# Scheduling of attention against the projection, pooling and gate matmuls, with weight-chunk buffering for the first q/k group

A Trainium2 kernel in Tile, reviewed for correctness before it was run.

## The reference

~~~python
import math
import jax, jax.numpy as jnp
from jax import lax
import numpy as np
D_MODEL = 2048
BATCH = 1
SEQ = 256
DEPTH = 1
CTX_LEN = 256
GRID_W = 64
ATTN_HEADS = 8
ATTN_HEAD_DIM = 64
ATTN_VALUE_DIM = 2 * ATTN_HEAD_DIM
ATTN_WIDTH = ATTN_HEADS * ATTN_VALUE_DIM
QK_WIDTH = 2 * ATTN_HEADS * ATTN_HEAD_DIM
ROPE_THETA = 10000.0
Q_BLOCK = 128
POOL_WINDOWS = (2, 4, 8, 16)
POOL_GROUPS = len(POOL_WINDOWS)
POOL_WIDTH = D_MODEL // 2
POOL_GROUP_DIM = POOL_WIDTH // POOL_GROUPS
N_BRANCHES = 2
D_FF = 4 * D_MODEL
EPS = 1e-6
Q_OFF = 0
K_OFF = Q_OFF + QK_WIDTH
V_OFF = K_OFF + QK_WIDTH
P_OFF = V_OFF + ATTN_WIDTH
G_OFF = P_OFF + POOL_WIDTH
IN_WIDTH = G_OFF + N_BRANCHES * D_MODEL
kernel_name = "hybrid_diffattn_pool_dit_layer"
def rmsnorm(x, w):
    xf = x.astype(jnp.float32)
    y = xf * lax.rsqrt(jnp.mean(xf * xf, axis=-1, keepdims=True) + EPS)
    return (y * w.astype(jnp.float32)).astype(x.dtype)
def modulate(x, w, shift, scale):
    return rmsnorm(x, w) * (1 + scale) + shift
def split_qk(t):
    B, L, _ = t.shape
    return t.reshape(B, L, 2 * ATTN_HEADS, ATTN_HEAD_DIM).transpose(0, 2, 1, 3)
def split_v(t):
    B, L, _ = t.shape
    return t.reshape(B, L, ATTN_HEADS, ATTN_VALUE_DIM).transpose(0, 2, 1, 3)
def axial_rope(x, row, col):
    half = x.shape[-1] // 2
    inv_freq = ROPE_THETA ** (-jnp.arange(0, half, 2, dtype=jnp.float32) / half)
    def rot(xa, pos):
        ang = pos.astype(jnp.float32)[:, None] * inv_freq[None, :]
        cos, sin = jnp.cos(ang), jnp.sin(ang)
        x1, x2 = xa[..., : half // 2], xa[..., half // 2:]
        return jnp.concatenate([x1 * cos - x2 * sin, x1 * sin + x2 * cos], axis=-1)
    xf = x.astype(jnp.float32)
    out = jnp.concatenate([rot(xf[..., :half], row), rot(xf[..., half:], col)], axis=-1)
    return out.astype(x.dtype)
def diff_attention(q, k, v, lam):
    B, _, Lq, dh = q.shape
    Lk = k.shape[2]
    nblk = Lq // Q_BLOCK
    qb = q.reshape(B, 2 * ATTN_HEADS, nblk, Q_BLOCK, dh).transpose(2, 0, 1, 3, 4)
    scale = dh ** -0.5
    def block(qi):
        s = jnp.einsum('bhqd,bhkd->bhqk', qi, k, preferred_element_type=jnp.float32) * scale
        p = jax.nn.softmax(s, axis=-1).reshape(B, ATTN_HEADS, 2, Q_BLOCK, Lk)
        a = (p[:, :, 0] - lam * p[:, :, 1]).astype(v.dtype)
        return jnp.einsum('bhqk,bhkd->bqhd', a, v)
    o = lax.map(block, qb)
    return o.transpose(1, 0, 2, 3, 4).reshape(B, Lq, ATTN_HEADS, ATTN_VALUE_DIM)
def multiscale_pool(u, pool_w, pool_scale):
    B, L, _ = u.shape
    uf = u.astype(jnp.float32)
    cs = jnp.pad(jnp.cumsum(uf, axis=1), ((0, 0), (1, 0), (0, 0)))
    t = jnp.arange(L)
    outs = []
    for g, w in enumerate(POOL_WINDOWS):
        sl = slice(g * POOL_GROUP_DIM, (g + 1) * POOL_GROUP_DIM)
        lo = jnp.clip(t - w // 2, 0, L)
        hi = jnp.clip(t + w - w // 2, 0, L)
        csg = cs[..., sl]
        mean = (csg[:, hi] - csg[:, lo]) / (hi - lo).astype(jnp.float32)[None, :, None]
        outs.append(mean - uf[..., sl])
    d = jnp.stack(outs, axis=2).astype(u.dtype)
    y = jnp.einsum('blgc,gcd->blgd', d, pool_w).reshape(B, L, POOL_WIDTH)
    return y * pool_scale
def token_mixer(q, k_all, v_all, pool_in, gate_logits, lam, lam_init, subln_w,
                pool_w, pool_scale, w_a_up, w_b_up, w_o):
    B, L = pool_in.shape[:2]
    heads = diff_attention(q, k_all, v_all, lam)
    heads = rmsnorm(heads, subln_w) * (1.0 - lam_init)
    y_a = heads.reshape(B, L, ATTN_WIDTH) @ w_a_up
    y_b = multiscale_pool(pool_in, pool_w, pool_scale) @ w_b_up
    g = jax.nn.sigmoid(gate_logits.astype(jnp.float32)).astype(y_a.dtype)
    g_a, g_b = g[..., :D_MODEL], g[..., D_MODEL:]
    return (g_a * y_a + g_b * y_b) @ w_o
def sq_relu_mlp(h, w1, w2):
    return jnp.square(jax.nn.relu(h @ w1)) @ w2
def setup_inputs(seed: int = 0) -> dict:
    key = jax.random.key(seed)
    ks = jax.random.split(key, 24)
    f32 = jnp.float32
    def nrm(k, shape, scale):
        return jax.random.normal(k, shape, f32) * scale
    return {
        "x": nrm(ks[0], (BATCH, SEQ, D_MODEL), 1.0),
        "c": nrm(ks[1], (BATCH, D_MODEL), 1.0),
        "ctx": nrm(ks[2], (BATCH, CTX_LEN, D_MODEL), 1.0),
        "c_ctx": nrm(ks[3], (D_MODEL,), 1.0),
        "w_mod": nrm(ks[4], (DEPTH, D_MODEL, 6 * D_MODEL), D_MODEL ** -0.5),
        "b_mod": nrm(ks[5], (DEPTH, 6 * D_MODEL), 0.02),
        "norm_attn_w": 1.0 + nrm(ks[6], (DEPTH, D_MODEL), 0.1),
        "w_in": nrm(ks[7], (DEPTH, D_MODEL, IN_WIDTH), D_MODEL ** -0.5),
        "q_norm_w": 1.0 + nrm(ks[8], (DEPTH, ATTN_HEAD_DIM), 0.1),
        "k_norm_w": 1.0 + nrm(ks[9], (DEPTH, ATTN_HEAD_DIM), 0.1),
        "lambda_q1": nrm(ks[10], (DEPTH, ATTN_HEAD_DIM), 0.1),
        "lambda_k1": nrm(ks[11], (DEPTH, ATTN_HEAD_DIM), 0.1),
        "lambda_q2": nrm(ks[12], (DEPTH, ATTN_HEAD_DIM), 0.1),
        "lambda_k2": nrm(ks[13], (DEPTH, ATTN_HEAD_DIM), 0.1),
        "subln_w": 1.0 + nrm(ks[14], (DEPTH, ATTN_VALUE_DIM), 0.1),
        "pool_w": nrm(ks[15], (DEPTH, POOL_GROUPS, POOL_GROUP_DIM, POOL_GROUP_DIM), POOL_GROUP_DIM ** -0.5),
        "pool_scale": 1.0 + nrm(ks[16], (DEPTH, POOL_WIDTH), 0.1),
        "w_a_up": nrm(ks[17], (DEPTH, ATTN_WIDTH, D_MODEL), ATTN_WIDTH ** -0.5),
        "w_b_up": nrm(ks[18], (DEPTH, POOL_WIDTH, D_MODEL), POOL_WIDTH ** -0.5),
        "w_o": nrm(ks[19], (DEPTH, D_MODEL, D_MODEL), D_MODEL ** -0.5),
        "norm_mlp_w": 1.0 + nrm(ks[20], (DEPTH, D_MODEL), 0.1),
        "w_ff1": nrm(ks[21], (DEPTH, D_MODEL, D_FF), D_MODEL ** -0.5),
        "w_ff2": nrm(ks[22], (DEPTH, D_FF, D_MODEL), D_FF ** -0.5),
    }
def reference(x, c, ctx, c_ctx, w_mod, b_mod, norm_attn_w, w_in, q_norm_w, k_norm_w,
              lambda_q1, lambda_k1, lambda_q2, lambda_k2, subln_w, pool_w, pool_scale,
              w_a_up, w_b_up, w_o, norm_mlp_w, w_ff1, w_ff2):
    L = x.shape[1]
    rows = L // GRID_W
    row = jnp.repeat(jnp.arange(rows), GRID_W)
    col = jnp.tile(jnp.arange(GRID_W), rows)
    x_ctx = ctx
    for l in range(DEPTH):
        last = l == DEPTH - 1
        lam_init = 0.8 - 0.6 * math.exp(-0.3 * l)
        lam = (jnp.exp(jnp.sum(lambda_q1[l].astype(jnp.float32) * lambda_k1[l].astype(jnp.float32)))
               - jnp.exp(jnp.sum(lambda_q2[l].astype(jnp.float32) * lambda_k2[l].astype(jnp.float32)))
               + lam_init)
        mod = (jax.nn.silu(c) @ w_mod[l] + b_mod[l])[:, None, :]
        sa, ca, ga, sm, cm, gm = jnp.split(mod, 6, axis=-1)
        mod_c = jax.nn.silu(c_ctx) @ w_mod[l] + b_mod[l]
        sa_c, ca_c, ga_c, sm_c, cm_c, gm_c = jnp.split(mod_c, 6, axis=-1)
        h_c = modulate(x_ctx, norm_attn_w[l], sa_c, ca_c)
        if last:
            p_c_kv = h_c @ w_in[l][:, K_OFF:P_OFF]
        else:
            p_c = h_c @ w_in[l]
            p_c_kv = p_c[..., K_OFF:P_OFF]
        k_c = rmsnorm(split_qk(p_c_kv[..., :QK_WIDTH]), k_norm_w[l])
        v_c = split_v(p_c_kv[..., QK_WIDTH:])
        h = modulate(x, norm_attn_w[l], sa, ca)
        p = h @ w_in[l]
        q = axial_rope(rmsnorm(split_qk(p[..., Q_OFF:K_OFF]), q_norm_w[l]), row, col)
        k = axial_rope(rmsnorm(split_qk(p[..., K_OFF:V_OFF]), k_norm_w[l]), row, col)
        v = split_v(p[..., V_OFF:P_OFF])
        k_all = jnp.concatenate([k, k_c], axis=2)
        v_all = jnp.concatenate([v, v_c], axis=2)
        mix = token_mixer(q, k_all, v_all, p[..., P_OFF:G_OFF], p[..., G_OFF:], lam, lam_init,
                          subln_w[l], pool_w[l], pool_scale[l], w_a_up[l], w_b_up[l], w_o[l])
        x = x + ga * mix
        x = x + gm * sq_relu_mlp(modulate(x, norm_mlp_w[l], sm, cm), w_ff1[l], w_ff2[l])
        if not last:
            q_c = rmsnorm(split_qk(p_c[..., Q_OFF:K_OFF]), q_norm_w[l])
            mix_c = token_mixer(q_c, k_c, v_c, p_c[..., P_OFF:G_OFF], p_c[..., G_OFF:], lam, lam_init,
                                subln_w[l], pool_w[l], pool_scale[l], w_a_up[l], w_b_up[l], w_o[l])
            x_ctx = x_ctx + ga_c * mix_c
            x_ctx = x_ctx + gm_c * sq_relu_mlp(modulate(x_ctx, norm_mlp_w[l], sm_c, cm_c),
                                               w_ff1[l], w_ff2[l])
    return x
_drawn_inputs = setup_inputs
def setup_inputs(seed=0):
    import zlib
    import numpy as np
    out = dict(_drawn_inputs(seed))
    spreads = {}
    factors = {'q_norm_w': 4.508,
     'k_norm_w': 3.719,
     'lambda_q1': 200.0,
     'lambda_q2': 158.096,
     'lambda_k2': 8.0}
    for name, (base, spread) in spreads.items():
        noise = np.random.default_rng([zlib.crc32(name.encode()), seed]).standard_normal(out[name].shape)
        drawn = base * np.exp(spread * noise) if base else spread * noise
        out[name] = __import__('jax').numpy.asarray(drawn.astype(out[name].dtype))
    for name, factor in factors.items():
        out[name] = (out[name] * factor).astype(out[name].dtype)
    return out
~~~

## The kernel before

This version read memory that it had not written, or went out of bounds:

~~~text
RuntimeError: Attempt to read data for sbuf tensor kT_1696 (id: 304) accessed memory that's potentially conflicting with
  - xT_64 (line 49, id: 8)
~~~

~~~python
import math
from functools import partial
from contextlib import ExitStack, nullcontext
import numpy as np
import concourse.bass as bass
import concourse.tile as tile
from concourse import mybir
from concourse._compat import with_exitstack
F32 = mybir.dt.float32
F32R = mybir.dt.float32r
AF = mybir.ActivationFunctionType
ALU = mybir.AluOpType
AX = mybir.AxisListType
P = 128
D = 2048
KT = D // P
T = 256
NH = 8
EPS = 1e-6
LAM0 = 0.8 - 0.6 * math.exp(0.0)
SQ_MAX = 3.39e38
SUM_MAX = 3.385e38
WINDOWS = (2, 4, 8, 16)
PRM = {}
_o = 0
for _n, _w in (("ident", 128), ("c", 16), ("cc", 16), ("bsa", 16), ("bca", 16), ("nw", 16),
               ("pscale", 8), ("subln", 1), ("edge", 60)):
    PRM[_n] = (_o, _o + _w)
    _o += _w
PRM_W = _o
PRQ = {}
_o = 0
for _n, _w in (("cos", 128), ("sin", 128), ("wq", 64), ("wk", 64), ("lq1", 64), ("lk1", 64),
               ("lq2", 64), ("lk2", 64)):
    PRQ[_n] = (_o, _o + _w)
    _o += _w
PRQ_W = _o
@with_exitstack
def layer(ctx: ExitStack, tc, a, out):
    nc = tc.nc
    pool = ctx.enter_context(tc.tile_pool(name="sb", bufs=1))
    psum = ctx.enter_context(tc.tile_pool(name="ps", bufs=8, space=bass.MemoryType.PSUM))
    act, vec, pe, gp = nc.scalar, nc.vector, nc.tensor, nc.gpsimd
    def bank(name):
        return psum.tile([P, 512], F32, tag="ps", name=name)
    def work(name, shape=None, dt=F32):
        return pool.tile(shape or [P, 512], dt, tag="w2", name=name, bufs=7)
    def s16(name, shape, dt=F32):
        return pool.tile(shape, dt, tag="s16", name=name, bufs=7)
    def s8(name, shape, dt=F32):
        return pool.tile(shape, dt, tag="s8", name=name, bufs=2)
    def small(name, n):
        return pool.tile([P, n], F32, tag="sm", name=name, bufs=12)
    def pairtile(name):
        return s16(name, [P, 2, 8, T], F32R)
    pin = tc.keep_in_program_order
    late = [None]
    credit = [0.0]
    waiting = []
    def later(n, fn):
        waiting.append([n, fn])
    def tick():
        for w in waiting:
            w[0] -= 1
        while waiting:
            due = [w for w in waiting if w[0] <= 0]
            if not due:
                break
            waiting.remove(due[0])
            due[0][1]()
    def flush():
        while waiting:
            waiting.pop(0)[1]()
    def raw_chunk(src, n=1024):
        raw = pool.tile([P, n], F32, tag="raw", name="raw", bufs=5)
        nc.sync.dma_start(raw, src)
        return raw
    stream = []
    def plan(name, *idx, rate=0.0):
        stream.append(((name,) + idx, rate))
    for m in range(9):
        for i in range(8 if m < 8 else 0):
            plan("w_ca" if i < 4 else "w_sa", m, i % 4)
            if i == 0 and m > 1:
                plan("w_q", 0, m - 2)
            if i == 2 and m > 0:
                plan("w_k", 0, m - 1)
        if m == 0:
            for i in range(4):
                plan("cT", i)
    for n, ch in (("w_q", 6), ("w_k", 7), ("w_q", 7)):
        plan(n, 0, ch)
    for n, g, rate in (("w_v", 0, 0.75), ("w_q", 1, 1.0), ("w_k", 1, 1.0), ("w_v", 1, 0.0)):
        for ch in range(8):
            plan(n, g, ch, rate=rate)
    for g in range(4):
        for i in range(4):
            plan("w_p", 2 * g + i // 2, i % 2, rate=0.0)
        if g > 0:
            plan("pool_w", g - 1)
    for fp in range(8):
        for n in ("w_ga_in", "w_gb_in"):
            for i in range(4):
                plan(n, 2 * fp + i // 2, i % 2, rate=0.64)
            if fp == 0 and n == "w_ga_in":
                plan("pool_w", 3)
        for n in ("w_b", "w_a"):
            for i in range(2):
                plan(n, 2 * fp + i, 0, rate=0.64)
    for g in range(4):
        for ch in range(8):
            plan("w_o", g, ch, rate=0.6 if g < 3 else 0.0)
            if g == 0:
                plan("x", ch // 4, ch % 4)
    for b in range(9):
        for k in range(KT if b < 8 else 0):
            plan("w_ff1", b, k, rate=0.25 if b or k > 3 else 0.0)
        for g in range(4 if b > 0 else 0):
            for ch in range(4):
                plan("w_ff2", b - 1, g, ch, rate=0.25)
    AHEAD = 2
    x1s = []
    first = []
    def x1_tile():
        if not x1s:
            x1s.append(s16("x1", [P, 2, D]))
        return x1s[0]
    loaded = []
    done = [0]
    def load_next():
        key, rate = stream[len(loaded)]
        src = a[key[0]]
        for i in key[1:]:
            src = src[i]
        if key[0] in ("cT", "x"):
            dst = cT[:, 4 * key[1]:4 * key[1] + 4, :] if key[0] == "cT" else x1_tile()[:, key[1], key[2] * 512:key[2] * 512 + 512]
            nc.sync.dma_start(dst, src)
            loaded.append((key, None, None))
            return
        n = src.shape[-1]
        raw = raw_chunk(src, n)
        if key[:2] in (("w_k", 0), ("w_q", 0)):
            if not first:
                first.append(s16("first", [P, 4, 1024], F32R))
            i = 0 if key[0] == "w_k" else 2
            hi, lo = first[0][:, i, :], first[0][:, i + 1, :]
        else:
            hi = pool.tile([P, n], F32R, tag="whi", name="whi", bufs=3)
            lo = pool.tile([P, n], F32R, tag="wlo", name="wlo", bufs=3)
        act.copy(hi, raw)
        vec.tensor_sub(lo, raw, hi.bitcast(F32))
        loaded.append((key, hi, lo))
        credit[0] += rate
        while credit[0] >= 1.0:
            credit[0] -= 1.0
            if late[0] is not None:
                next(late[0], None)
    def wchunk(*key):
        while len(loaded) < min(done[0] + 1 + AHEAD, len(stream)) or loaded[done[0]][1] is None:
            if loaded and done[0] < len(loaded) and loaded[done[0]][1] is None:
                done[0] += 1
                continue
            load_next()
        got, hi, lo = loaded[done[0]]
        assert got == key, (got, key)
        loaded[done[0]] = None
        done[0] += 1
        tick()
        return hi, lo
    def split(hi, lo, src):
        act.copy(hi, src)
        vec.tensor_sub(lo, src, hi.bitcast(F32))
    def mm3(o, l_hi, l_lo, r_hi, r_lo, start, stop):
        pe.matmul(o, l_hi, r_hi, start=start, stop=False)
        pe.matmul(o, l_hi, r_lo, start=False, stop=False)
        pe.matmul(o, l_lo, r_hi, start=False, stop=stop)
    def rsq(v, n, div, tag=None):
        mk = (lambda nm: small(nm, n)) if n <= 16 else (lambda nm: work(nm, [P, n]))
        y = pool.tile([P, n], F32, tag=tag, name=tag, bufs=2) if tag else mk("rq_y")
        pin(act.activation(y, v, AF.Ln, scale=div * 2.0 ** -64, bias=epsb))
        act.activation(y, y, AF.Exp, scale=-0.5, bias=ebias)
        t = mk("rq_t")
        vec.scalar_tensor_tensor(t, y, -0.5 * div, y, ALU.mult, ALU.mult)
        vec.scalar_tensor_tensor(t, v, EPS / div, t, ALU.add, ALU.mult)
        vec.scalar_tensor_tensor(y, t, 1.5, y, ALU.add, ALU.mult)
        return y
    prm = pool.tile([P, PRM_W], F32, tag="prm", name="prm")
    prq = s8("prq", [P, PRQ_W])
    nc.sync.dma_start(prm, a["prm"])
    xT = s16("xT", [P, KT, T])
    cT = s16("cT", [P, KT, T])
    for i in range(4):
        nc.sync.dma_start(xT[:, 4 * i:4 * i + 4, :], a["xT"][i])
    nc.scalar.dma_start(prq, a["prq"])
    def pr(name):
        lo, hi = PRM[name]
        return prm[:, lo:hi]
    def pq(name):
        lo, hi = PRQ[name]
        return prq[:, lo:hi]
    ident = pr("ident")
    ones = pool.tile([P, P], F32R, tag="ones", name="ones")
    vec.memset(ones.bitcast(F32), 1.0)
    ebias = pool.tile([P, 1], F32, tag="ebias", name="ebias")
    vec.memset(ebias, -32.0 * math.log(2.0))
    epsb = pool.tile([P, 1], F32, tag="epsb", name="epsb")
    vec.memset(epsb, EPS * 2.0 ** -64)
    mean = pool.tile([P, P], F32, tag="mean", name="mean")
    vec.memset(mean, 1.0 / P)
    sg = work("sg", [P, 32])
    act.activation(sg, prm[:, PRM["c"][0]:PRM["cc"][1]], AF.Sigmoid)
    tc.keep_in_program_order(act.preload_act_table_set("natural_log_exp_and_others"))
    sil = pool.tile([P, 2, KT], F32, tag="sil", name="sil")
    vec.tensor_mul(sil.rearrange("p a k -> p (a k)"), sg, prm[:, PRM["c"][0]:PRM["cc"][1]])
    cv = s8("cv", [P, KT, P], F32R)
    vec.memset(cv.bitcast(F32), 0.0)
    silk = sil.rearrange("p a k -> p k a")
    act.copy(cv[:, :, 0:2], silk)
    vec.tensor_sub(cv[:, :, 2:4], silk, cv[:, :, 0:2].bitcast(F32))
    b1 = small("b1", 16)
    vec.tensor_scalar(b1, pr("bca"), 1.0, None, ALU.add)
    tabs = pool.tile([P, 4, 2, 64], F32, tag="tabs", name="tabs")
    wkt = pool.tile([P, 64], F32, tag="wkt", name="wkt")
    vec.tensor_copy(wkt, pq("wk"))
    for i, w in enumerate(("wq", "wk")):
        wv = pq(w)
        for t in range(2):
            vec.tensor_mul(tabs[:, 2 * i, t, :], pq("cos")[:, t * 64:t * 64 + 64], wv)
            so = tabs[:, 2 * i + 1, t, :].rearrange("p (a b f) -> p a b f", a=2, b=2)
            si = pq("sin")[:, t * 64:t * 64 + 64].rearrange("p (a b f) -> p a b f", a=2, b=2)
            wr = wv.rearrange("p (a b f) -> p a b f", a=2, b=2)
            for b in range(2):
                vec.tensor_mul(so[:, :, b, :], si[:, :, b, :], wr[:, :, 1 - b, :])
    lm = work("lm", [P, 2, 64])
    lam2 = small("lam2", 2)
    for i in range(2):
        vec.tensor_mul(lm[:, i, :], pq(f"lq{i + 1}"), pq(f"lk{i + 1}"))
    vec.reduce_sum(lam2, lm, axis=AX.X)
    act.activation(lam2, lam2, AF.Exp)
    nlam = pool.tile([P, 1], F32, tag="nlam", name="nlam")
    vec.tensor_sub(nlam, lam2[:, 1:2], lam2[:, 0:1])
    vec.tensor_scalar(nlam, nlam, -LAM0, None, ALU.add)
    sub8 = pool.tile([P, 1], F32, tag="sub8", name="sub8")
    vec.tensor_scalar(sub8, pr("subln"), 1.0 - LAM0, None, ALU.mult)
    hL = [pairtile(f"hL{i}") for i in range(2)]
    hC = [pairtile(f"hC{i}") for i in range(2)]
    def act_slice(tiles, k, part):
        return tiles[k // 8][:, part, k % 8, :]
    def tok(tiles, k, part, t):
        return tiles[k // 8][:, part, k % 8, t * P:t * P + P]
    def mod_chunk(m, i, ps):
        hi, lo = wchunk("w_ca" if i < 4 else "w_sa", m, i % 4)
        o = ps[:, i // 4 * 256:i // 4 * 256 + 256]
        for kk in range(4):
            k = 4 * (i % 4) + kk
            sl = slice(kk * 256, kk * 256 + 256)
            pe.matmul(o, cv[:, k, :], hi[:, sl], start=(k == 0), stop=False)
            pe.matmul(o, cv[:, k, :], lo[:, sl], start=False, stop=(k == 15))
    def mod_rows(ps):
        rows = work("rows", [4, 512])
        act.copy(rows, ps[0:4, :])
        return rows
    def mod_columns(j, rows):
        pt = bank("modT")
        for i in range(4):
            pe.transpose(pt[:, 4 * i:4 * i + 4], rows[:, i * P:i * P + P], ident[0:4, 0:4])
        ms = small("ms", 16)
        act.copy(ms, pt[:, 0:16])
        m3 = ms.rearrange("p (i c) -> p i c", c=4)
        col = small("col", 8)
        c3 = col.rearrange("p (i c) -> p i c", c=2)
        vec.tensor_add(c3, m3[:, :, 0:2], m3[:, :, 2:4])
        ks = slice(2 * j, 2 * j + 2)
        vec.tensor_add(c3[:, 0:2, :], c3[:, 0:2, :], b1[:, ks].unsqueeze(2).broadcast_to([P, 2, 2]))
        vec.tensor_mul(c3[:, 0:2, :], c3[:, 0:2, :], pr("nw")[:, ks].unsqueeze(2).broadcast_to([P, 2, 2]))
        vec.tensor_add(c3[:, 2:4, :], c3[:, 2:4, :], pr("bsa")[:, ks].unsqueeze(2).broadcast_to([P, 2, 2]))
        return c3
    def hidden(j, t, c3):
        src, h = ((xT, hL), (cT, hC))[t]
        hw = work("hw", [P, 2, T])
        r = rms[t]
        ht = h[j // 4]
        for kk in range(2):
            k8 = (2 * j) % 8 + kk
            u = hw[:, kk, :]
            bias = c3[:, 2 + kk, t:t + 1]
            vec.scalar_tensor_tensor(u, src[:, 2 * j + kk, :], c3[:, kk, t:t + 1], r, ALU.mult, ALU.mult)
            act.activation(ht[:, 0, k8, :], u, AF.Identity, bias=bias)
            vec.scalar_tensor_tensor(ht[:, 1, k8, :], u, bias, ht[:, 0, k8, :].bitcast(F32), ALU.add, ALU.subtract)
    def tokens(nt):
        return [(hL, 0), (hL, 1), (hC, 0), (hC, 1)][:nt]
    def xmm(banks, toks, k, hi, lo, sl, first, last):
        for ps, (h, t) in zip(banks, toks):
            mm3(ps, tok(h, k, 0, t), tok(h, k, 1, t), hi[:, sl], lo[:, sl], first, last)
    def xstat(w, banks, toks, nk=8):
        for ch in range(nk):
            hi, lo = wchunk(*w, ch)
            order = [(kk, t) for kk in range(2) for t in range(len(banks))]
            if ch == nk - 1:
                order.sort(key=lambda o: o[1])
            for kk, t in order:
                k = 2 * ch + kk
                xmm([banks[t]], [toks[t]], k, hi, lo, slice(kk * 512, kk * 512 + 512), k == 0, k == 2 * nk - 1)
            yield len(banks)
    def qk_evac(ps, tt, g, dest, tab, wait):
        raw = work("qraw")
        act.copy(raw, ps)
        sq = work("qsq")
        act.activation(sq, ps, AF.Square)
        ss = small("qss", 8)
        vec.reduce_sum(ss, sq.rearrange("p (h d) -> p h d", d=64), axis=AX.X)
        r = rsq(ss, 8, 1.0 / 64)
        r3 = raw.rearrange("p (h d) -> p h d", d=64)
        vec.tensor_mul(r3, r3, r.unsqueeze(2).broadcast_to([P, 8, 64]))
        m1 = work("qm1")
        m3 = m1.rearrange("p (h d) -> p h d", d=64)
        if tt < 2:
            vec.tensor_mul(m3, r3, tabs[:, tab, tt, :].unsqueeze(1).broadcast_to([P, 8, 64]))
            m2 = work("qm2")
            for ax in range(2):
                for b in range(2):
                    o = ax * 32 + b * 16
                    i = ax * 32 + (1 - b) * 16
                    vec.tensor_mul(m2.rearrange("p (h d) -> p h d", d=64)[:, :, o:o + 16], r3[:, :, i:i + 16],
                                   tabs[:, tab + 1, tt, o:o + 16].unsqueeze(1).broadcast_to([P, 8, 16]))
            gp.tensor_add(m1, m1, m2)
        else:
            vec.tensor_mul(m3, r3, wkt.unsqueeze(1).broadcast_to([P, 8, 64]))
        def turn():
            pt = bank("qkT")
            for i in range(4):
                pin(pe.transpose(pt[:, i * P:i * P + P], m1[:, i * P:i * P + P], ident))
            act.copy(dest[:, 4 * g:4 * g + 4, tt * P:tt * P + P], pt.rearrange("p (i t) -> p i t", t=P))
        later(wait, turn)
    def square_sums(src, eng, sb, i):
        sq = [work("sq") for _ in range(2)]
        for h in range(2):
            k = 4 * i + 2 * h
            xs = src[:, k:k + 2, :].rearrange("p a t -> p (a t)")
            act.activation(sq[h], xs, AF.Square)
        eng.tensor_add(sq[0], sq[0], sq[1])
        return lambda: [pin(pe.matmul(sb[:, 0:T], mean, sq[0][:, h * T:h * T + T], start=(i + h == 0), stop=(i + h == 4)))
                        for h in range(2)]
    def first_group(w, bs, j):
        hi, lo = wchunk(w, 0, j)
        at = tokens(len(bs))
        for t0 in range(0, len(bs), 2):
            for kk in range(2):
                k = 2 * j + kk
                for t in (t0, t0 + 1):
                    xmm([bs[t]], [at[t]], k, hi, lo, slice(kk * 512, kk * 512 + 512), k == 0, k == KT - 1)
                    yield
    def steps(g, n):
        for _ in range(n):
            next(g)
    sb = bank("ssq")
    for i in range(4):
        square_sums(xT, vec, sb, i)()
    rms = [rsq(sb[:, 0:T], T, P / D, "aT")]
    ps = bank("mod")
    for i in range(8):
        mod_chunk(0, i, ps)
    while len(loaded) < 12:
        load_next()
    sb = bank("ssq")
    sums = [square_sums(cT, gp, sb, i) for i in range(2)]
    rows = mod_rows(ps)
    sums += [square_sums(cT, gp, sb, i) for i in range(2, 4)]
    for m in range(1, 8):
        ps = bank("mod")
        for i in range(8):
            mod_chunk(m, i, ps)
            if i == 0:
                if m == 1:
                    kb = [bank(f"k0_{t}") for t in range(4)]
                else:
                    if m == 2:
                        qb = [bank(f"q0_{t}") for t in range(2)]
                    gq = first_group("w_q", qb, m - 2)
                    steps(gq, 2)
                c3 = mod_columns(m - 1, rows)
                hidden(m - 1, 0, c3)
                if m > 1:
                    hidden(m - 1, 1, c3)
            elif i == 1:
                if m > 1:
                    steps(gq, 2)
            else:
                if i == 2:
                    gk = first_group("w_k", kb, m - 1)
                steps(gk, 1 if i < 6 else 2)
            if m == 1 and 0 < i < 4:
                for add in sums[2 * i - 2:2 * i]:
                    add()
                if i == 2:
                    rms.append(rsq(sb[:, 0:T], T, P / D, "aT"))
                elif i == 3:
                    hidden(0, 1, c3)
        rows = mod_rows(ps)
    c3 = mod_columns(7, rows)
    hidden(7, 0, c3)
    hidden(7, 1, c3)
    steps(first_group("w_q", qb, 6), 4)
    steps(first_group("w_k", kb, 7), 8)
    steps(first_group("w_q", qb, 7), 4)
    qT = s8("qT", [P, NH, T])
    kT = s16("kT", [P, NH, 2 * T])
    for t in range(4):
        qk_evac(kb[t], t, 0, kT, 2, 2 + t)
    for t in range(2):
        qk_evac(qb[t], t, 0, qT, 0, 6 + t)
    ga_bc = s8("ga_bc", [P, D])
    mods = {}
    def late_gen():
        for name in ("ga", "cm", "sm", "gm"):
            if name == "ga":
                dst = ga_bc
            elif name == "gm":
                mods["gm"] = s8("gm_bc", [P, D])
                dst = mods["gm"]
            else:
                if "sb" not in mods:
                    mods["sb"] = s16("sb", [P, 2, D])
                dst = mods["sb"][:, 0 if name == "cm" else 1, :]
            for half in range(2):
                acc = pool.tile([P, 1024], F32, tag="macc", name="macc", bufs=2)
                gp.memset(acc, 0.0)
                nc.gpsimd.dma_start(acc[0:1, :], a["b_" + name][half])
                for k in range(KT):
                    raw = raw_chunk(a["w_" + name][half, k])
                    vec.scalar_tensor_tensor(acc, raw, sil[:, 0, k:k + 1], acc, ALU.mult, ALU.add)
                    yield
                for q in range(2):
                    ah, al = work("ah", dt=F32R), work("al", dt=F32R)
                    split(ah, al, acc[:, q * 512:q * 512 + 512])
                    later(4 + q, partial(late_sum, name, ah, al, 2 * half + q,
                                         dst[:, half * 1024 + q * 512:half * 1024 + q * 512 + 512]))
    def late_sum(name, ah, al, i, o):
        ps = bank("late")
        pin(pe.matmul(ps, ones, ah, start=True, stop=False))
        pe.matmul(ps, ones, al, start=False, stop=True)
        if name == "cm":
            wr = work("nmw")
            nc.gpsimd.dma_start(wr, a["nmw"][i])
            vec.scalar_tensor_tensor(o, ps, 1.0, wr, ALU.add, ALU.mult)
        else:
            act.copy(o, ps)
    late[0] = late_gen()
    v = s16("v", [P, 4, 1024])
    def v_group(g):
        bs = [bank(f"v{g}_{t}") for t in range(4)]
        yield from xstat(("w_v", g), bs, tokens(4))
        for t in range(4):
            act.copy(v[:, t, g * 512:g * 512 + 512], bs[t])
    def k_group(g):
        bs = [bank(f"k{g}_{t}") for t in range(4)]
        yield from xstat(("w_k", g), bs, tokens(4))
        for t in range(4):
            qk_evac(bs[t], t, g, kT, 2, 2 + t)
    def q_group(g):
        bs = [bank(f"q{g}_{t}") for t in range(2)]
        for _ in xstat(("w_q", g), bs, tokens(2)):
            yield 0
        for t in range(2):
            qk_evac(bs[t], t, g, qT, 0, 3 + t)
    oT = pairtile("oT")
    heads = [0]
    aTs = {}
    ob = {}
    def scores(h, qt):
        pp, mx, sm = [], small("mx", 2), small("sm2", 2)
        bs = []
        for p in range(2):
            ps = bank("sc")
            sl = slice(64 * p, 64 * p + 64)
            pe.matmul(ps, qT[sl, h, qt * P:qt * P + P], kT[sl, h, :], start=True, stop=True)
            vec.reduce_max(mx[:, p:p + 1], ps, axis=AX.X)
            bs.append(ps)
        vec.tensor_scalar(mx, mx, -0.125, None, ALU.mult)
        for p in range(2):
            e = work("e")
            act.activation(e, bs[p], AF.Exp, bias=mx[:, p:p + 1], scale=0.125, accum_out=sm[:, p:p + 1])
            pp.append(e)
        r = small("rs", 2)
        vec.reciprocal(r, sm)
        vec.tensor_mul(r[:, 1:2], r[:, 1:2], nlam)
        act.activation(pp[1], pp[1], AF.Copy, scale=r[:, 1:2])
        vec.scalar_tensor_tensor(pp[0], pp[0], r[:, 0:1], pp[1], ALU.mult, ALU.add)
        return pp[0]
    def a_transpose(h, qt, at):
        if qt == 0:
            aTs[h] = pool.tile([P, 4, T], F32, tag="aT", name="aT", bufs=2)
        pt = bank("aTp")
        for i in range(4):
            pin(pe.transpose(pt[:, i * P:i * P + P], at[:, i * P:i * P + P], ident))
        act.copy(aTs[h][:, :, qt * P:qt * P + P], pt.rearrange("p (i t) -> p i t", t=P))
    def av(h):
        if h % 2 == 0:
            ob[h // 2] = bank("ob")
        ps = ob[h // 2]
        for kc in range(4):
            pe.matmul(ps[:, (h % 2) * T:(h % 2) * T + T], v[:, kc, h * P:h * P + P], aTs[h][:, kc, :],
                      start=(kc == 0), stop=(kc == 3))
        if h % 2 == 1:
            osb = work("osb")
            act.copy(osb, ps)
            sq = work("osq")
            act.activation(sq, ps, AF.Square)
            gp.tensor_scalar(sq, sq, SQ_MAX, None, ALU.min)
            def norm():
                sp = bank("osum")
                pin(pe.matmul(sp, mean, sq, start=True, stop=True))
                r = rsq(sp, 512, 1.0)
                vec.scalar_tensor_tensor(r, sp, SUM_MAX / P, r, ALU.is_lt, ALU.mult)
                vec.scalar_tensor_tensor(osb, osb, sub8, r, ALU.mult, ALU.mult)
                o2 = osb.rearrange("p (a t) -> p a t", t=T)
                split(oT[:, 0, h - 1:h + 1, :], oT[:, 1, h - 1:h + 1, :], o2)
                heads[0] += 2
            later(4, norm)
    def attention(h0, h1):
        units = [(h, qt) for h in range(h0, h1) for qt in range(2)]
        prev = None
        for u in units + [None]:
            cur = scores(*u) if u else None
            if prev is not None:
                (h, qt), at = prev
                a_transpose(h, qt, at)
                if qt == 1 and h > h0:
                    av(h - 1)
            if u is None:
                yield
                av(h1 - 1)
            prev = (u, cur)
            yield
    ybh = [None]
    diff = []
    def pooling():
        yb = pairtile("yb")
        ybh[0] = yb
        diff.clear()
        for g, w in enumerate(WINDOWS):
            ps = bank("pin")
            for i in range(2):
                for kc in range(2):
                    hi, lo = wchunk("w_p", 2 * g + i, kc)
                    for kk in range(8):
                        k = 8 * kc + kk
                        sl = slice(kk * P, kk * P + P)
                        mm3(ps[:, i * T:i * T + T], hi[:, sl], lo[:, sl], act_slice(hL, k, 0), act_slice(hL, k, 1),
                            k == 0, k == KT - 1)
                    yield 2
            s0 = 8 - w // 2
            sums = []
            for i in range(2):
                src, oth = work("za", [P, T + 16]), work("zb", [P, T + 16])
                gp.memset(src[:, 0:8], 0.0)
                gp.memset(src[:, T + 8:T + 16], 0.0)
                act.copy(src[:, 8:T + 8], ps[:, i * T:i * T + T])
                step, n = 1, T + 16
                while step < w:
                    n -= step
                    gp.tensor_add(oth[:, 0:n], src[:, 0:n], src[:, step:step + n])
                    src, oth = oth, src
                    step *= 2
                sums.append(src[:, s0:s0 + T])
            later(2, partial(pool_diff, g, w, ps, sums))
            if g > 0:
                pool_out(g - 1)
    def pool_diff(g, w, ps, sums):
        d = work("d")
        n0, n1 = w // 2, w // 2 - 1
        e0 = PRM["edge"][0] + sum(x - 1 for x in WINDOWS[:g]) * 2
        for i, s in enumerate(sums):
            pin(vec.tensor_mul(s[:, 0:n0], s[:, 0:n0], prm[:, e0:e0 + n0]))
            if n1:
                vec.tensor_mul(s[:, T - n1:T], s[:, T - n1:T], prm[:, e0 + n0:e0 + n0 + n1])
            sl = slice(i * T, i * T + T)
            vec.scalar_tensor_tensor(d[:, sl], s, 1.0 / w, ps[:, sl], ALU.mult, ALU.subtract)
        dh = work("dh", dt=F32R)
        dl = work("dl", dt=F32R)
        split(dh, dl, d)
        diff.append((dh, dl))
    def pool_out(g):
        dh, dl = diff[g]
        wh, wl = wchunk("pool_w", g)
        pd = bank("pd")
        for i in range(2):
            for k in range(2):
                sl = slice(k * T + i * P, k * T + i * P + P)
                mm3(pd[:, i * T:i * T + T], wh[:, sl], wl[:, sl], dh[:, k * T:k * T + T],
                    dl[:, k * T:k * T + T], k == 0, k == 1)
        y = work("py", [P, 2, T])
        for i in range(2):
            act.activation(y[:, i, :], pd[:, i * T:i * T + T], AF.Copy, scale=pr("pscale")[:, 2 * g + i:2 * g + i + 1])
        split(ybh[0][:, 0, 2 * g:2 * g + 2, :], ybh[0][:, 1, 2 * g:2 * g + 2, :], y)
    mix = []
    def wstat(ps, w, f, nkc, tiles):
        for i in range(2):
            for kc in range(nkc):
                hi, lo = wchunk(w, f + i, kc)
                for kk in range(8):
                    k = 8 * kc + kk
                    sl = slice(kk * P, kk * P + P)
                    mm3(ps[:, i * T:i * T + T], hi[:, sl], lo[:, sl], act_slice(tiles, k, 0), act_slice(tiles, k, 1),
                        k == 0, k == 8 * nkc - 1)
                yield 2
    def gates():
        for fp in range(8):
            if fp % 4 == 0:
                mix.append(pairtile(f"mix{fp // 4}"))
            part = []
            for gname in ("w_ga_in", "w_gb_in"):
                pg = bank("pg")
                yield from wstat(pg, gname, 2 * fp, 2, hL)
                sgm = work("sgm")
                act.activation(sgm, pg, AF.Sigmoid)
                part.append(sgm)
                if fp == 0 and gname == "w_ga_in":
                    pool_out(3)
            for i, wname in ((1, "w_b"), (0, "w_a")):
                if wname == "w_a":
                    assert heads[0] == NH
                py = bank("pyy")
                yield from wstat(py, wname, 2 * fp, 1, [oT] if wname == "w_a" else [ybh[0]])
                vec.tensor_mul(part[i], part[i], py)
            vec.tensor_add(part[0], part[0], part[1])
            k8 = (2 * fp) % 8
            m = mix[fp // 4]
            split(m[:, 0, k8:k8 + 2, :], m[:, 1, k8:k8 + 2, :], part[0].rearrange("p (a t) -> p a t", t=T))
    def run(bulk, side, every):
        n = -every
        for w in bulk:
            n += w
            while n >= every:
                n -= every
                next(side, None)
    def chain(*gens):
        for g in gens:
            yield from g
    run(v_group(0), iter(()), 1)
    run(chain(q_group(1), k_group(1), v_group(1), pooling(), gates()), attention(0, 8), 4.6)
    flush()
    tc.keep_in_program_order(act.preload_act_table_set("natural_log_exp_and_others"))
    x1 = x1_tile()
    ssq = small("ssq8", 8)
    yt = s16("yt", [P, 2, D])
    for g in range(4):
        bs = [bank(f"wo{t}") for t in range(2)]
        for _ in xstat(("w_o", g), bs, [(mix, 0), (mix, 1)]):
            pass
        gs = slice(g * 512, g * 512 + 512)
        if g == 3:
            while "gm" not in mods:
                next(late[0])
            flush()
        with (tc.high_priority(2000) if g == 3 else nullcontext()):
            tmp = [work("xtmp") for t in range(2)]
            for t in range(2):
                vec.tensor_mul(tmp[t], bs[t], ga_bc[:, gs])
            for t in range(2):
                vec.tensor_add(x1[:, t, gs], tmp[t], x1[:, t, gs])
                sq = work("x1sq")
                act.activation(sq, x1[:, t, gs], AF.Square, accum_out=ssq[:, 4 * t + g:4 * t + g + 1])
            if g == 3:
                rv = small("rv", 2)
                vec.reduce_sum(rv, ssq.rearrange("p (t g) -> p t g", g=4), axis=AX.X)
                r2 = rsq(rv, 2, 1.0 / D)
        for t in range(2):
            vec.tensor_mul(yt[:, t, gs], x1[:, t, gs], mods["sb"][:, 0, gs])
    h2 = [pairtile(f"h2_{i}") for i in range(2)]
    def hidden2(kp):
        fs = slice(kp * T, kp * T + T)
        pt = bank("h2T")
        for t in range(2):
            vec.scalar_tensor_tensor(yt[:, t, fs], yt[:, t, fs], r2[:, t:t + 1], mods["sb"][:, 1, fs], ALU.mult, ALU.add)
            for kk in range(2):
                pe.transpose(pt[:, kk * T + t * P:kk * T + t * P + P],
                             yt[:, t, kp * T + kk * P:kp * T + kk * P + P], ident)
        k8 = (2 * kp) % 8
        ht = h2[kp // 4]
        split(ht[:, 0, k8:k8 + 2, :], ht[:, 1, k8:k8 + 2, :], pt.rearrange("p (a t) -> p a t", t=T))
    acc = s16("acc", [P, 2, D])
    acts = {}
    def ff1(b):
        bs = [bank(f"f1_{i}") for i in range(4)]
        for k in range(KT):
            if b == 0 and k % 2 == 0:
                for kp in ((0, 1) if k == 0 else (k // 2 + 1,)):
                    if kp < 8:
                        hidden2(kp)
            hi, lo = wchunk("w_ff1", b, k)
            for f in range(8):
                sl = slice(f * P, f * P + P)
                o = bs[f // 2][:, (f % 2) * T:(f % 2) * T + T]
                mm3(o, hi[:, sl], lo[:, sl], act_slice(h2, k, 0), act_slice(h2, k, 1),
                    k == 0 and f % 2 == 0, k == KT - 1 and f % 2 == 1)
        at = pairtile("act")
        acts[b] = at
        for i in range(4):
            r = work("relu")
            act.activation(r, bs[i], AF.Relu)
            sq = work("rsq2")
            gp.tensor_mul(sq, r, r)
            split(at[:, 0, 2 * i:2 * i + 2, :], at[:, 1, 2 * i:2 * i + 2, :], sq.rearrange("p (a t) -> p a t", t=T))
    def ff2(b):
        at = [acts[b]]
        for g in range(4):
            bs = [bank(f"f2_{t}") for t in range(2)]
            for _ in xstat(("w_ff2", b, g), bs, [(at, 0), (at, 1)], nk=4):
                pass
            gs = slice(g * 512, g * 512 + 512)
            for t in range(2):
                if b == 0:
                    act.copy(acc[:, t, gs], bs[t])
                elif b < 7:
                    vec.tensor_add(acc[:, t, gs], bs[t], acc[:, t, gs])
                else:
                    n = 256 if g == 3 else 512
                    for c in range(0, 512, n):
                        o = work("o", [P, n])
                        cs = slice(g * 512 + c, g * 512 + c + n)
                        vec.tensor_mul(o, bs[t][:, c:c + n], mods["gm"][:, cs])
                        vec.tensor_add(o, o, acc[:, t, cs])
                        nc.sync.dma_start(out[t * P:t * P + P, cs], o)
    ff1(0)
    for b in range(8):
        if b < 7:
            ff1(b + 1)
        else:
            for g in range(4):
                gs = slice(g * 512, g * 512 + 512)
                for t in range(2):
                    gp.tensor_mul(acc[:, t, gs], acc[:, t, gs], mods["gm"][:, gs])
                    gp.tensor_add(acc[:, t, gs], acc[:, t, gs], x1[:, t, gs])
        ff2(b)
def _xs(w):
    k, n = w.shape
    return w.reshape(k // 256, 2, P, n // 512, 512).transpose(3, 0, 2, 1, 4).reshape(n // 512, k // 256, P, 1024)
def _ws(w):
    k, n = w.shape
    return w.reshape(k // 1024, 8, P, n // P, P).transpose(3, 0, 2, 1, 4).reshape(n // P, k // 1024, P, 1024)
def _ko(w):
    k, n = w.shape
    return w.reshape(k // P, P, n // 1024, 1024).transpose(2, 0, 1, 3)
def _cols(v):
    return v.reshape(-1, P).T
def _layout(inp):
    f = {k: np.asarray(v) for k, v in inp.items()}
    m = {}
    def put(name, arr):
        m[name] = np.ascontiguousarray(arr)
    for n, s in (("xT", "x"), ("cT", "ctx")):
        put(n, f[s][0].T.reshape(4, 4, P, T).transpose(0, 2, 1, 3))
    put("x", f["x"][0].reshape(2, P, 4, 512).transpose(0, 2, 1, 3))
    wm, bm = f["w_mod"][0], f["b_mod"][0]
    chunk = {n: slice(i * D, (i + 1) * D) for i, n in enumerate(("sa", "ca", "ga", "sm", "cm", "gm"))}
    for n in ("ca", "sa"):
        put("w_" + n, wm[:, chunk[n]].reshape(4, 4, P, 8, 256).transpose(3, 0, 2, 1, 4).reshape(8, 4, P, 1024))
    for n in ("ga", "cm", "sm", "gm"):
        put("w_" + n, _ko(wm[:, chunk[n]]))
        put("b_" + n, bm[chunk[n]].reshape(2, 1, 1024))
    put("nmw", np.broadcast_to(f["norm_mlp_w"][0].reshape(4, 1, 512), (4, P, 512)))
    wi = f["w_in"][0]
    put("w_q", _xs(wi[:, 0:1024]))
    put("w_k", _xs(wi[:, 1024:2048]))
    put("w_v", _xs(wi[:, 2048:3072]))
    put("w_p", _ws(wi[:, 3072:4096]))
    put("w_ga_in", _ws(wi[:, 4096:6144]))
    put("w_gb_in", _ws(wi[:, 6144:8192]))
    put("pool_w", f["pool_w"][0].reshape(4, 2, P, T).transpose(0, 2, 1, 3).reshape(4, P, 512))
    put("w_a", _ws(f["w_a_up"][0]))
    put("w_b", _ws(f["w_b_up"][0]))
    put("w_o", _xs(f["w_o"][0]))
    put("w_ff1", _ko(f["w_ff1"][0]))
    w2 = f["w_ff2"][0].reshape(8, 1024, D)
    put("w_ff2", np.stack([_xs(w2[b]) for b in range(8)]))
    edge = []
    t = np.arange(T)
    for w in WINDOWS:
        cnt = np.clip(t + w // 2, 0, T) - np.clip(t - w // 2, 0, T)
        e = np.float32(w) / cnt.astype(np.float32)
        ee = np.concatenate([e[:w // 2], e[T - (w // 2 - 1):] if w > 2 else e[:0]])
        edge.append(np.concatenate([ee, np.zeros(2 * (w - 1) - len(ee), np.float32)]))
    edge = np.concatenate(edge)
    pc = {"ident": np.eye(P, dtype=np.float32), "c": _cols(f["c"][0]), "cc": _cols(f["c_ctx"]),
          "bsa": _cols(bm[chunk["sa"]]), "bca": _cols(bm[chunk["ca"]]), "nw": _cols(f["norm_attn_w"][0]),
          "pscale": _cols(f["pool_scale"][0]), "subln": f["subln_w"][0][:, None],
          "edge": np.broadcast_to(edge, (P, len(edge)))}
    prm = np.zeros((P, PRM_W), np.float32)
    for n, v in pc.items():
        lo = PRM[n][0]
        prm[:, lo:lo + v.shape[1]] = v
    m["prm"] = prm
    inv = (np.float32(10000.0) ** (-np.arange(0, 32, 2, dtype=np.float32) / np.float32(32))).astype(np.float32)
    row = (t // 64).astype(np.float32)[:, None] * inv[None]
    col = (t % 64).astype(np.float32)[:, None] * inv[None]
    cos = np.concatenate([np.cos(row), np.cos(row), np.cos(col), np.cos(col)], 1)
    sin = np.concatenate([-np.sin(row), np.sin(row), -np.sin(col), np.sin(col)], 1)
    pc = {"cos": cos.reshape(2, P, 64).transpose(1, 0, 2).reshape(P, 128),
          "sin": sin.reshape(2, P, 64).transpose(1, 0, 2).reshape(P, 128),
          "wq": f["q_norm_w"], "wk": f["k_norm_w"], "lq1": f["lambda_q1"], "lk1": f["lambda_k1"],
          "lq2": f["lambda_q2"], "lk2": f["lambda_k2"]}
    prq = np.zeros((P, PRQ_W), np.float32)
    for n, v in pc.items():
        lo, hi = PRQ[n]
        prq[:, lo:hi] = np.broadcast_to(v, (P, hi - lo))
    m["prq"] = prq
    return m
def kernel(**inputs):
    import concourse.bacc as bacc
    from concourse.bass_utils import run_bass_kernel_spmd
    arrays = _layout(inputs)
    nc = bacc.Bacc("TRN2", target_bir_lowering=False, num_devices=1)
    aps = {n: nc.dram_tensor(f"in_{n}_dram", v.shape, mybir.dt.from_np(v.dtype), kind="ExternalInput").ap()
           for n, v in arrays.items()}
    out = nc.dram_tensor("out_0_dram", (T, D), F32, kind="ExternalOutput").ap()
    with tile.TileContext(nc) as tc:
        layer(tc, aps, out)
    r = run_bass_kernel_spmd(nc, [{f"in_{n}_dram": v for n, v in arrays.items()}], core_ids=[0])
    return r.results[0]["out_0_dram"].reshape(1, T, D)
~~~

## The change

The attention generator runs beside the second k/v group and the pooling. It now waits until the q and k transposes of a head group, and the v columns it multiplies, have been emitted. The last k and q chunks of the first group move from the shared `first` tile to the rotating `whi`/`wlo` buffers. The interleave period becomes `EVERY = 4.4` and head normalisation follows `av` after three weight chunks instead of four, so that all heads finish before the gates read `oT`.

~~~diff
--- before.py
+++ after.py
@@ -19,8 +19,9 @@
 EPS = 1e-6
 LAM0 = 0.8 - 0.6 * math.exp(0.0)
 SQ_MAX = 3.39e38
 SUM_MAX = 3.385e38
+EVERY = 4.4
 WINDOWS = (2, 4, 8, 16)
 PRM = {}
 _o = 0
 for _n, _w in (("ident", 128), ("c", 16), ("cc", 16), ("bsa", 16), ("bca", 16), ("nw", 16),
@@ -138,9 +139,9 @@
             loaded.append((key, None, None))
             return
         n = src.shape[-1]
         raw = raw_chunk(src, n)
-        if key[:2] in (("w_k", 0), ("w_q", 0)):
+        if key[:2] in (("w_k", 0), ("w_q", 0)) and key[2] < 7:
             if not first:
                 first.append(s16("first", [P, 4, 1024], F32R))
             i = 0 if key[0] == "w_k" else 2
             hi, lo = first[0][:, i, :], first[0][:, i + 1, :]
@@ -301,8 +302,9 @@
             for kk, t in order:
                 k = 2 * ch + kk
                 xmm([banks[t]], [toks[t]], k, hi, lo, slice(kk * 512, kk * 512 + 512), k == 0, k == 2 * nk - 1)
             yield len(banks)
+    turned = [0, 0]
     def qk_evac(ps, tt, g, dest, tab, wait):
         raw = work("qraw")
         act.copy(raw, ps)
         sq = work("qsq")
@@ -330,8 +332,9 @@
             pt = bank("qkT")
             for i in range(4):
                 pin(pe.transpose(pt[:, i * P:i * P + P], m1[:, i * P:i * P + P], ident))
             act.copy(dest[:, 4 * g:4 * g + 4, tt * P:tt * P + P], pt.rearrange("p (i t) -> p i t", t=P))
+            turned[g] += 1
         later(wait, turn)
     def square_sums(src, eng, sb, i):
         sq = [work("sq") for _ in range(2)]
         for h in range(2):
@@ -446,13 +449,15 @@
         else:
             act.copy(o, ps)
     late[0] = late_gen()
     v = s16("v", [P, 4, 1024])
+    values = [0]
     def v_group(g):
         bs = [bank(f"v{g}_{t}") for t in range(4)]
         yield from xstat(("w_v", g), bs, tokens(4))
         for t in range(4):
             act.copy(v[:, t, g * 512:g * 512 + 512], bs[t])
+        values[0] += 4
     def k_group(g):
         bs = [bank(f"k{g}_{t}") for t in range(4)]
         yield from xstat(("w_k", g), bs, tokens(4))
         for t in range(4):
@@ -494,8 +499,9 @@
         for i in range(4):
             pin(pe.transpose(pt[:, i * P:i * P + P], at[:, i * P:i * P + P], ident))
         act.copy(aTs[h][:, :, qt * P:qt * P + P], pt.rearrange("p (i t) -> p i t", t=P))
     def av(h):
+        assert h < values[0]
         if h % 2 == 0:
             ob[h // 2] = bank("ob")
         ps = ob[h // 2]
         for kc in range(4):
@@ -515,13 +521,15 @@
                 vec.scalar_tensor_tensor(osb, osb, sub8, r, ALU.mult, ALU.mult)
                 o2 = osb.rearrange("p (a t) -> p a t", t=T)
                 split(oT[:, 0, h - 1:h + 1, :], oT[:, 1, h - 1:h + 1, :], o2)
                 heads[0] += 2
-            later(4, norm)
+            later(3, norm)
     def attention(h0, h1):
         units = [(h, qt) for h in range(h0, h1) for qt in range(2)]
         prev = None
         for u in units + [None]:
+            while u and turned[u[0] // 4] < 6 or prev and prev[0][1] == 1 and values[0] < prev[0][0]:
+                yield
             cur = scores(*u) if u else None
             if prev is not None:
                 (h, qt), at = prev
                 a_transpose(h, qt, at)
@@ -637,9 +645,9 @@
     def chain(*gens):
         for g in gens:
             yield from g
     run(v_group(0), iter(()), 1)
-    run(chain(q_group(1), k_group(1), v_group(1), pooling(), gates()), attention(0, 8), 4.6)
+    run(chain(q_group(1), k_group(1), v_group(1), pooling(), gates()), attention(0, 8), EVERY)
     flush()
     tc.keep_in_program_order(act.preload_act_table_set("natural_log_exp_and_others"))
     x1 = x1_tile()
     ssq = small("ssq8", 8)
~~~

## The check

The check is the build for the chip, then a run in the instruction-level simulator with its race detector on. The run must end, and the outputs must be finite and agree with the reference within bounds. The ways it can end:

A. it passes
B. a data race: two accesses to the same memory (SBUF, PSUM or DRAM) that nothing orders, a PSUM bank conflict among them
C. a semaphore race: a wait that different increments can meet, or an increment or clear that is not ordered with a wait and can change what the wait sees
D. deadlock or hang: instructions wait on each other for ever, whether the build finds the cycle, the simulator stops, or the run times out
E. NaN or inf turns up in an output or on the way
F. wrong values: finite, but they differ from the reference by more than the check allows
G. a read of memory that was never written or still holds another tile's data, or an access out of bounds
H. the build refuses the kernel: no space, an operand or instruction that the hardware rules do not allow, or a check of the builder such as low-precision accumulation
I. the chip stops the program with an error

## The review, before the run

**kT and qT (the old failure).** `scores` reads `kT[sl, h, :]`, and the only writer is `turn`.
- Call c of `attention` comes at bulk weight W ≥ 4.4(c+1).
- Calls 1 to 8 emit heads 0–3. `turned[0]` reaches 6 on the seventh chunk of `v_group(0)`, before any call.
- Call 9 (head 4) falls at W=44, or 48 after rounding. The k turns wait 2..5 chunks into `v_group(1)`, so `turned[1]` is 4 or 5 and the generator yields.
- Call 10 at W=52 follows the fifth v chunk. `turned[1]` is 6, so all four k blocks and both q blocks are written. Safe.

**v.** `av(4)` is emitted in call 14 at W=66 or 68. `values[0] += 4` runs when the chain leaves `v_group(1)`, before the first pooling chunk is yielded. The guard's `values[0] < prev[0][0]` matches `av(h - 1)`. Safe.

**heads.** Call 19 emits `av(7)` at W=88 or 90, and `norm` follows three chunks later. The `heads[0] == NH` assert comes at W=116. Safe.

**`first`.** With `AHEAD = 2`, consuming mod chunk (7,7) loads `w_k` 7 before the last two steps of `w_k` 6. Consuming `w_q` 6 loads `w_q` 7 before its own matmuls. `key[2] < 7` sends both late chunks to `whi`/`wlo`, so neither overwrites live data. Earlier chunks are safe: `w_k` m-1 is loaded at (m,1), after the previous k steps ended at (m-1,7). `w_q` m-2 is loaded at (m-1,7), after its predecessor ended at (m-1,1).

**`whi`/`wlo`, three slots.** The order is (7,6), (7,7), k7, q7, v0. Each reuse is three chunks back when the slots are released in order. The 4, 8 and 4 `steps` emit every matmul of w_q 6, w_k 7 and w_q 7, so no slot has later readers. Safe.

**s16 slots.** kT takes xT's slot and v takes cT's. oT (v chunk 4) takes `first`, and yb and mix0 take the hC pair after `v_group(1)`. sb and mix1 take kT and v after attention ends. At most seven are live.

**w2, seven slots: least trusted.** The faster pace makes tight points, among them these two.
- Call 8 holds three `m1`, `osb`, `osq`, the previous `at` and two `e`, which is eight. The second `e` waits. The transposes that release `at` are on TensorE and do not depend on it; aTp finds a bank.
- After pooling chunk 8, the live tiles are `at`, `dh`, `dl`, `osb`, `osq` and one sum. `za` plus `zb` make eight. `zb` waits on GpSimd, while the norm matmul and `pool_out(0)` on TensorE use already loaded weights and release `osq`, `dh` and `dl`.

Neither point closes a cycle, even with each engine in program order. The unchanged group-0 q evacuation also reaches eight (five `m1`, `raw`, new `m1`, `m2`), and it was built before. Call 7 peaks at exactly seven.

**PSUM.** The peak in `v_group(1)` is four v banks, one `ob` and two `sc`, so seven of eight. The front phase uses kb 4, qb 2, mod and modT, which is eight. Groups sharing a bank run one after the other. In `ff1` only the even half starts. By the Trainium skill's PSUM page, a start clears written-bits for the bank, not data, so the odd half's first write overwrites.

**aT, two buffers.** `av(h)` precedes the allocation of head h+2. Both `rms` tiles are dead by then.

**Keys.** Consumption order q1, k1, v1, pooling, gates matches `plan`, and `pool_w` follows each group. `diff[g]` is filled before `pool_out(g)`.

**Late modulation.** Credits give 22 steps before v1, zero during v1 and one during pooling, so sb is first written in the gates. The change does not move this.

**Numerics.** The arithmetic is untouched: hi/lo weight products, fp32 scores and the overflow clamp on head squares. The earlier run stopped before outputs were compared, which leaves a residue for wrong values.

Chances: A 0.77, B 0.02, C 0.01, D 0.07, E 0.02, F 0.06, G 0.03, H 0.02, I 0.00.

Forecast: A

## The result

The version passed the check.

## Why

**kT.** The earlier run stopped on a read of `kT_1696` that conflicted with `xT_64`, and counting finds that read.
- Side call c comes once the bulk weight W reaches `every` times (c+1). Call 9 is the first for head 4.
- At 4.6 it came at W=48: 32 from `k_group(1)` plus four chunks of `v_group(1)`.
- The k transposes wait 2, 3, 4 and 5 chunks, so three of four had been emitted. `scores` reads the whole of `kT[sl, h, :]`, and its last 128 columns for group 1 were still unwritten.

The new `while u and turned[u[0] // 4] < 6` closes this. `turned[g] += 1` stands inside `turn`, after the copy into `dest`, so six means four k blocks and two q blocks are emitted. Call 9 now meets 4 or 5 and yields. Call 10 runs at W=52, after the fifth chunk, and finds 6.

`EVERY = 4.4` alone would have moved call 9 to W=44 or 48, no later than before. Counting in `qk_evac` instead of `turn` would have let the early read through.

**`first`.** By count, the old code held a second fault that its run stopped too early to judge.
- Consuming the last mod chunk loaded `w_k` 7 into `first[0][:, 0:2, :]`, before the last two steps of `w_k` 6 were emitted.
- Consuming `w_q` 6 loaded `w_q` 7 over it, before any of its matmuls.

Both overwrites lie inside one tile, so no slot wait protects them: a matmul emitted after the copy reads the new weights. That would give wrong values (not run). With `key[2] < 7`, both late chunks go to `whi`/`wlo`. There, each new tile needs a slot released by an earlier tile of its tag, the third before it when they are released in order, and `w_q` 6, which stays in `first`, is not counted. In that order, `w_k` 7, `w_q` 7 and `w_v` chunk 0 follow mod chunks (7,5), (7,6) and (7,7). `w_v` chunk 1, loaded while `w_q` 7 is consumed, follows `w_k` 7, and `w_v` chunk 2, loaded while `w_v` chunk 0 is consumed, follows `w_q` 7. The `steps` calls of 8 and 4 have emitted all the matmuls of `w_k` 7 and `w_q` 7 by then. A step count one short would have dropped the last matmuls of that chunk, because the generator is thrown away after the call.

**v.** `av(4)` comes in call 14, at W=66 or 68. `values[0] += 4` runs when `v_group(1)` resumes after W=64. By this count the second half of the guard never yields. It and `assert h < values[0]` protect against a changed pace.

**oT.** `av(7)` comes at W=88 or 90, its `norm` three chunks later, and `assert heads[0] == NH` after W=116. The build passed that assert. By count, the new guard at 4.6 with a wait of four chunks would also have met it, with `av(7)` at W=92 (not run).

**Slots and banks.** kT reuses xT's slot; the old message shows that pair. The w2 tag has seven slots, and some points ask for an eighth. The holders are released by TensorE work, such as the transposes of `at`, that does not depend on the waiting tile. The build found no cycle, the run ended, and the race detector reported nothing, PSUM included.

**What stays open.** No run has the guard without the `first` change, or the reverse, and none varies `EVERY` or the `norm` wait alone. The numerical margin is not shown: the outputs agree within bounds that are not printed. That the w2 peaks are harmless rests on the completed build and run together with the count.

## On a chip

No chip run is shown. The result leans on ScalarE's `Exp` and `Ln` tables and on the rounding of the `F32R` hi/lo split: the Trainium skill's ScalarE page measures `exp` off by up to 165 ULP on the chip, and nothing shown says that the simulator reproduces that error or that rounding.

## The review in hindsight

The forecast was right. The deciding step was the count of the new guard: call 9 finds `turned[1]` at 4 or 5 and yields, and call 10 at W=52 finds 6. Closing `first` with the load positions under `AHEAD = 2` was the other step that mattered.

At least two counts were loose.
- "Credits give 22 steps before v1" is one too many. The second `w_v` chunk is loaded while consuming `w_q` 7, when the credit reaches 1.5 but `late[0]` is still `None`, so that step is lost and 21 remain.
- The w2 count left out `ah` and `al`. The seventeenth late step creates four of them while `w_k` chunk 1 of group 1 is consumed. With one `m1` and two `e`, call 1 also reaches seven, and so does call 2 with `at` and two `e`. Neither exceeds the pool, so the conclusion stands, but "Call 7 peaks at exactly seven" was not the only full point.

The review also did not run the old pace through its own formula. That gives `turned[1]` = 5 at W=48 and ties the earlier error to one missing k block.

## What to carry to other kernels

When work is emitted by interleaved generators, count at which trip each consumer is emitted against the trip that emits its last producer. A guard should count the writes themselves, at the line that emits them, rather than rely on a pace constant. A prefetch that writes into a fixed part of one tile gets no slot protection, so check that every reader of the old contents is emitted before the load. For a shared tag, list every tile in it, including those made by background generators, before trusting a peak.
